# Hybrid attention and gated mixing layer, prompt pass plus paged decode

A Trainium2 kernel in Tile, and a series of changes to it. Each change is traced through the code, then its result is given.

The first phase normalises and transposes the prompt tokens, multiplies them by column units of `w_in` held as `hi` and `lo` float32r parts, and stores queries, keys, values and gate rows in DRAM tiles. The second phase goes head by head: `maxima` finds each query's softmax shift, and `values` forms probabilities with `Exp`, splits them, and multiplies them by the values a few tiles later through `avq`. `merge` interleaves the two generators, gives spare tensor-engine time to `filler`, and runs delayed callbacks through `later` and `pump`. `decode_attention` handles the paged sample tokens as a generator resumed between other work. The tensor engine keeps the order of the code; other instructions are ordered by tracked dependencies and by slots of `s8` (16), `s4` (11), `t2` (10) and the PSUM tags.

## The kernel

This version passes the check below. Parts that the changes do not touch are left out, as marked.

~~~python
from contextlib import ExitStack
import concourse.bass as bass
import concourse.tile as tile
from concourse import bass_utils, mybir
from concourse.masks import make_identity
from concourse._compat import with_exitstack
F32 = mybir.dt.float32
F32R = mybir.dt.float32r
BF16 = mybir.dt.bfloat16
I32 = mybir.dt.int32
AF = mybir.ActivationFunctionType
ALU = mybir.AluOpType
AX = mybir.AxisListType
PSUM = bass.MemoryType.PSUM
DRAM = bass.MemoryType.DRAM
P = 128
SEQ = 2048
D = 1024
KT = D // P
NT = SEQ // P
NH = 8
HD = 64
NG = 4
EPS = 1e-6
SCALE = HD ** -0.5
BIG = 1e30
DB = 8
NPG = 4
D_IN = 3592
OQ, OK, OV, OF = 0, 512, 1024, 1536
OZA, OU, OGV, OZC = 1544, 2056, 2568, 3080
NCP = 2
FILL = 0.42
LAG = 4600.0
AVLAG = 3
WK = 10
FGAP = 3000.0
NSC = 3
NTP = 2
NAV = 2
KB0 = (0, 4, 12, 24)
QCS = (0, 1, 2, 3)
POOLSUM = (1, 3)
MLEAD = 1.5
MOFF = 0.2
ACLAG = 4000.0
DEC = 10
@with_exitstack
def hymba_step(ctx, tc, x_prompt, x_sample, cache_k, cache_v, cache_logf, page_table, g_norm, w_in,
               b_f, g_q, g_k, g_v, w_s, b_s, w_out,
               y_prompt, y_sample, k_prompt, v_prompt, logf_prompt,
               k_sample, v_sample, logf_sample, gv_sample):
    nc = tc.nc
    n_phys = cache_k.shape[1]
    x = x_prompt[0]
    xs = x_sample.rearrange("b s d -> (b s) d")
# ... lines 57 to 70 left out
    const = ctx.enter_context(tc.tile_pool(name="const", bufs=1))
    big = ctx.enter_context(tc.tile_pool(name="big", bufs=16))
    med = ctx.enter_context(tc.tile_pool(name="med", bufs=11))
    wk = ctx.enter_context(tc.tile_pool(name="wk", bufs=WK))
    sm = ctx.enter_context(tc.tile_pool(name="sm", bufs=12))
    dr = ctx.enter_context(tc.tile_pool(name="dr", bufs=1, space=DRAM))
    cnt = [0]
    def tname(t):
        cnt[0] += 1
        return f"{t}_{cnt[0]}"
    def s8(dt=F32, t="s8"):
        return big.tile([P, 2048], dt, tag="s8", name=tname(t))
    def s4(dt=F32, t="s4"):
        return med.tile([P, D], dt, tag="s4", name=tname(t))
    def raw2():
        return med.tile([P, 512], F32, tag="raw", bufs=3, name=tname("raw"))
    def s2(dt=F32, t="s2"):
        return wk.tile([P, 512], dt, tag="t2", name=tname(t))
    def small(n):
        return sm.tile([P, 8], F32, tag="sm", name=tname("sm"))[:, :n]
    pool_of = {}
    def bank(tag, n=512):
        pool, bufs = pool_of[tag]
        return pool.tile([P, n], F32, tag=tag, bufs=bufs, name=tname(tag))
    class Pe:
        clock = 0.0
        waiting = []
        given = 0
    def pe(ns):
        Pe.clock += ns
    def later(ns, fn):
        Pe.given += 1
        Pe.waiting.append((Pe.clock + ns, Pe.given, fn))
        Pe.waiting.sort(key=lambda w_: w_[:2])
    def pump(all_=False):
        while Pe.waiting and (all_ or Pe.waiting[0][0] <= Pe.clock):
            Pe.waiting.pop(0)[2]()
    def mm(out, lhsT, rhs, start, stop, ns):
        nc.tensor.matmul(out, lhsT, rhs, start=start, stop=stop)
        pe(ns)
    def transpose(out, in_, idn):
        nc.tensor.transpose(out, in_, idn)
        pe(109)
    ctx.enter_context(tc.manual_schedule(engines={mybir.EngineType.PE}))
    ident = const.tile([P, P], F32, name="ident")
    make_identity(nc, ident)
    identb = const.tile([P, P], BF16, name="identb")
    nc.vector.tensor_copy(identb, ident)
    maskf = s2(t="maskf")[:, :P]
    nc.gpsimd.memset(maskf, 0.0)
    nc.gpsimd.affine_select(maskf, maskf, pattern=[[-1, P]], compare_op=ALU.is_ge, fill=BIG,
                            base=0, channel_multiplier=1)
    maskb = const.tile([P, 2, P], BF16, name="maskb")
# ... lines 124 to 129 left out
    mhalf = const.tile([P, 8], F32, name="mhalf")
    nc.gpsimd.memset(mhalf, -0.5)
    zero1 = const.tile([P, 1], F32, name="zero1")
    nc.gpsimd.memset(zero1, 0.0)
    pt_sb = const.tile([1, DB * NPG], I32, name="pt_sb")
    nc.gpsimd.dma_start(pt_sb, page_table.rearrange("b n -> (b n)").unsqueeze(0))
    gT = const.tile([P, KT], F32, name="gT")
    nc.scalar.dma_start(gT, g_norm[0].rearrange("(k p) -> p k", p=P), allow_slow_non_contiguous=True)
    gqk = const.tile([P, 2, HD], F32, name="gqk")
# ... lines 139 to 141 left out
    bfb = const.tile([P, NH], F32, name="bfb")
    nc.gpsimd.dma_start(bfb, b_f[0].partition_broadcast(P))
    gvT = const.tile([P, NG], F32, name="gvT")
    nc.gpsimd.dma_start(gvT, g_v[0].rearrange("(g c) -> c g", g=NG), allow_slow_non_contiguous=True)
    bsb = const.tile([P, NG, P], F32, name="bsb")
    nc.gpsimd.dma_start(bsb.rearrange("p g t -> p (g t)"),
                        b_s[0].rearrange("g t -> (g t)").partition_broadcast(P))
    w00 = const.tile([DB, NG], F32, name="w00")
    nc.gpsimd.dma_start(w00, w_s[0][:, 0, 0].partition_broadcast(DB), allow_slow_non_contiguous=True)
    fz_all = const.tile([P, NT, NH], F32, name="fz_all")
    last = const.tile([NH, 4], F32, name="last")
    kbias = const.tile([P, NH, 40], F32, name="kbias")
    qref = const.tile([P, NH, 4], F32, name="qref")
    wst = s4(F32R, "wst").rearrange("s (g t) -> s g t", g=NG)
    hTs = const.tile([P, KT, 40], F32R, name="hTs")
    qk_hi = dr.tile([2 * 512, SEQ], F32, name="qk_hi")
    qk_lo = dr.tile([2 * 512, SEQ], F32, name="qk_lo")
    v_st = dr.tile([SEQ, NH, P], F32, name="v_st")
    mixT = dr.tile([512, SEQ], F32, name="mixT")
    mT = dr.tile([512, SEQ], F32, name="mT")
    zT = dr.tile([512, SEQ], F32, name="zT")
    aT = dr.tile([2, 512, SEQ], F32, name="aT")
    cT = dr.tile([NH, SEQ], F32, name="cT")
    rT = dr.tile([NH, SEQ], F32, name="rT")
    p_s = dr.tile([DB, D_IN], F32, name="p_s")
    q_s = dr.tile([DB, 512], F32, name="q_s")
    ones_d = dr.tile([2, SEQ], F32, name="ones_d")
    mrow = dr.tile([NH, 2, SEQ], F32, name="mrow")
    lastd = dr.tile([NH, 4], F32, name="lastd")
    tiny = dr.tile([3, DB, NH], F32, name="tiny")
    def rstd_of(ss, n, rows, inv_n):
        r = small(n)[:rows]
        nc.gpsimd.tensor_scalar(r, ss, inv_n, EPS, op0=ALU.mult, op1=ALU.add)
        nc.gpsimd.tensor_tensor(r, r, mhalf[:rows, :n], op=ALU.pow)
        return r
    def split(hi, lo, src, eng):
        if eng == "act":
            nc.scalar.copy(hi, src)
        else:
            nc.gpsimd.tensor_scalar(hi, src, 1.0, 0.0, op0=ALU.mult, op1=ALU.add)
        nc.vector.tensor_tensor(lo, src, hi.bitcast(F32), op=ALU.subtract)
    def split_weights(hi, lo, src, g, eng):
        if eng == "act":
            nc.scalar.activation(hi, src, AF.Copy, scale=g)
        else:
            nc.gpsimd.tensor_scalar(hi, src, g, 0.0, op0=ALU.mult, op1=ALU.add)
        nc.vector.scalar_tensor_tensor(lo, src, g, hi.bitcast(F32), op0=ALU.mult, op1=ALU.subtract)
    def log_sigmoid(out, z, rows, n):
# ... lines 190 to 202 left out
        nc.vector.scalar_tensor_tensor(out, z, 0.0, c, op0=ALU.min, op1=ALU.subtract)
    def load_unit(segs, raws=None):
        n = sum(m for _, m in segs)
        out = []
        for k in range(KT):
            if k % 2 == 0:
                hi, lo = (s4(F32R, t)[:, :2 * n].rearrange("p (k f) -> p k f", k=2) for t in ("wh", "wl"))
            raw = (raws[k] if raws else raw2())[:, :n]
            c0 = 0
            for (o, m) in segs:
                nc.sync.dma_start(raw[:, c0:c0 + m], w[k * P:(k + 1) * P, o:o + m])
                c0 += m
            split_weights(hi[:, k % 2], lo[:, k % 2], raw, gT[:, k:k + 1], "pool" if k % 2 else "act")
            out.append((hi[:, k % 2], lo[:, k % 2]))
        return out
    hT = []
    def norm_tile(xa, xv, rows=P):
        nc.sync.dma_start(xv, xa)
        junk = wk.tile([P, D], BF16, tag="t2", name=tname("junk"))[:rows]
        ss = small(1)[:rows]
        nc.scalar.activation(junk, xv, AF.Square, bias=zero1[:rows], accum_out=ss)
        r = rstd_of(ss, 1, rows, 1.0 / D)
        nc.vector.tensor_scalar(xv, xv, r, None, op0=ALU.mult)
        return xv
    xpair = {}
    def norm_prompt(i):
        if i < NT - 2:
            if i % 2 == 0:
                xpair[i // 2] = s8(t="xp")
            xv = xpair[i // 2][:, (i % 2) * D:(i % 2 + 1) * D]
        else:
            xv = s4(t="xt")
        return norm_tile(x[i * P:(i + 1) * P], xv)
# ... lines 236 to 248 left out
    def turn_sample(hv):
        pt = bank("tp")
        for k in range(KT):
            transpose(pt[:, k * DB:(k + 1) * DB], hv[:, k * P:(k + 1) * P], ident[:DB, :DB])
        p3 = pt[:, :KT * DB].rearrange("p (k t) -> p k t", k=KT)
        nc.vector.memset(hTs.bitcast(F32), 0.0)
        split(hTs[:, :, 0:DB], hTs[:, :, 32:32 + DB], p3, "act")
    def tok_products(unit, n, i):
        hi, lo = hT[i // 2]
        t = slice((i % 2) * P, (i % 2 + 1) * P)
        po = bank("acc")
        for k in range(KT):
            wh, wl = unit[k]
            mm(po[:, :n], hi[:, k, t], wh, k == 0, False, n * 0.422)
            mm(po[:, :n], hi[:, k, t], wl, False, False, n * 0.422)
            mm(po[:, :n], lo[:, k, t], wh, False, k == KT - 1, n * 0.422)
            pump()
        return po
    def sample_products(unit, n, segs):
        po = bank("acc")
        for k in range(KT):
            wh, wl = unit[k]
            mm(po[:40, :n], hTs[:, k], wh, k == 0, False, n * 0.422)
            mm(po[:40, :n], hTs[:, k], wl, False, k == KT - 1, n * 0.422)
            pump()
        t = s2()
        nc.scalar.copy(t[:DB, :n], po[32:32 + DB, :n])
        nc.vector.tensor_tensor(t[:DB, :n], t[:DB, :n], po[:DB, :n], op=ALU.add)
        c0 = 0
        for (o, m) in segs:
            nc.gpsimd.dma_start(p_s[:, o:o + m], t[:DB, c0:c0 + m])
            c0 += m
    def normed(src, n, width, rows=P):
        sq = s2(t="sq")[:rows, :n * width]
        nc.scalar.activation(sq, src, AF.Square, bias=zero1[:rows])
        ss = small(n)[:rows]
        nc.vector.tensor_reduce(ss, sq.rearrange("p (n d) -> p n d", n=n), axis=AX.X, op=ALU.add)
        r = rstd_of(ss, n, rows, 1.0 / width)
        o = s2(t="nrm")[:rows]
        ov = o[:, :n * width].rearrange("p (n d) -> p n d", n=n)
        nc.vector.tensor_tensor(ov, src.rearrange("p (n d) -> p n d", n=n),
                                r.unsqueeze(2).to_broadcast([rows, n, width]), op=ALU.mult)
        return o, ov
    def mul_g(ov, a, b, gap, width, rows=P):
        nc.vector.tensor_tensor(ov[:, a:b], ov[:, a:b], gap.unsqueeze(1).to_broadcast([rows, b - a, width]),
                                op=ALU.mult)
    def qkv_tile(u, unit, i):
        po = tok_products(unit, 392 if u == 3 else 384, i)
        t0 = i * P
        hs = list(range(6 * u, 6 * u + 6))
        nq = len([h for h in hs if h < 8])
        nk = len([h for h in hs if 8 <= h < 16])
        nv = len([h for h in hs if h >= 16])
        m = nq + nk
        if m:
            o, ov = normed(po[:, :m * HD], m, HD)
            if nq:
                mul_g(ov, 0, nq, gqk[:, 0], HD)
            if nk:
                mul_g(ov, nq, m, gqk[:, 1], HD)
                h0 = hs[nq] - 8
                nc.sync.dma_start(k_out[t0:t0 + P, h0 * HD:(h0 + nk) * HD], o[:, nq * HD:m * HD])
            cols = m * HD
            f0 = hs[0] * HD
            def turn():
                pt = bank("tp")
                for j in range(m // 2):
                    transpose(pt[:, j * P:(j + 1) * P], o[:, j * P:(j + 1) * P], ident)
                hi, lo = s2(F32R, "qkh")[:, :cols], s2(F32R, "qkl")[:, :cols]
                split(hi, lo, pt[:, :cols], "act")
                for src, dst in ((hi, qk_hi), (lo, qk_lo)):
                    nc.sync.dma_start(dst[f0:f0 + cols, t0:t0 + P].rearrange("(j p) t -> p j t", p=P),
                                      src.rearrange("p (j t) -> p j t", t=P).bitcast(F32))
            later(LAG, turn)
        if nv:
            c0 = m * HD
            h0 = hs[m] - 16
            vo = s2(t="vo")
            nc.scalar.copy(vo[:, :nv * HD], po[:, c0:c0 + nv * HD])
            nc.sync.dma_start(v_out[t0:t0 + P, h0 * HD:(h0 + nv) * HD], vo[:, :nv * HD])
            for a in range(0, nv, 4):
                b = min(nv, a + 4)
                sv = s2(F32R, "vs")[:, :(b - a) * P].rearrange("p (n e) -> p n e", e=P)
                pv = po[:, c0 + a * HD:c0 + b * HD].rearrange("p (n d) -> p n d", d=HD)
                split(sv[:, :, :HD], sv[:, :, HD:], pv, "act")
                nc.sync.dma_start(v_st[t0:t0 + P, h0 + a:h0 + b], sv.bitcast(F32))
        if u == 3:
            nc.vector.tensor_tensor(fz_all[:, i], po[:, 384:392], bfb, op=ALU.add)
    def gv_tile(unit, i):
# ... lines 338 to 341 left out
        def mix():
# ... lines 343 to 356 left out
            nc.sync.dma_start(mixT[:, i * P:(i + 1) * P].rearrange("(g c) t -> c g t", c=P), mx3)
        later(LAG, mix)
    def feat_steps(po, unit, f0, cp):
        for cc in range(2):
            hi, lo = hT[2 * cp + cc]
            pv = po[:, cc * 256:(cc + 1) * 256]
            for k in range(KT):
# ... lines 364 to 367 left out
                mm(pv, b, hi[:, k], False, k == KT - 1, 109)
                yield 327
    def run_steps(g):
        for n, _ in enumerate(g):
            pump()
            if n % DEC == DEC - 1:
                next(dgen, None)
    def twice_silu(po):
        th, sz = s2(t="th"), s2(t="sz")
        nc.scalar.activation(th, po, AF.Tanh, bias=zero1, scale=0.5)
        nc.vector.scalar_tensor_tensor(sz, th, 1.0, po, op0=ALU.add, op1=ALU.mult)
        return sz
    def cols_of(t, f, cp):
        return t[f * P:(f + 1) * P, cp * 512:(cp + 1) * 512]
    def u_steps(unit, f0, f, cp, tag):
        mx = s2(t="mxu")
        nc.sync.dma_start(mx, cols_of(mixT, f, cp))
        po = bank(tag)
        yield from feat_steps(po, unit, f0, cp)
        nc.vector.scalar_tensor_tensor(mx, mx, 0.5, po, op0=ALU.mult, op1=ALU.mult)
        return mx
    def zc_steps(unit, f0, f, cp, tag, mx):
        po = bank(tag)
        yield from feat_steps(po, unit, f0, cp)
        sz = twice_silu(po)
        nc.gpsimd.tensor_tensor(mx, mx, sz, op=ALU.mult)
        nc.sync.dma_start(cols_of(mT, f, cp), mx)
    def za_steps(unit, f0, f, cp, tag):
        po = bank(tag)
        yield from feat_steps(po, unit, f0, cp)
        nc.sync.dma_start(cols_of(zT, f, cp), twice_silu(po))
    def uz_steps(uu, fu, uc, fc, f, cp, tag):
        mx = yield from u_steps(uu, fu, f, cp, tag)
        yield from zc_steps(uc, fc, f, cp, tag, mx)
    def gates():
        css = []
        on = s2(t="on")[:8]
        nc.vector.memset(on, 1.0)
        nc.sync.dma_start(ones_d.rearrange("r (n t) -> (r n) t", n=4), on)
        ones8 = s2(t="ones8")[:NH]
        nc.vector.memset(ones8, 1.0)
        lf = s2(t="lf")[:, :NT * NH]
        log_sigmoid(lf, fz_all.rearrange("p n h -> p (n h)"), P, NT * NH)
        lf3 = lf.rearrange("p (n h) -> p n h", h=NH)
        nc.sync.dma_start(lf_out.rearrange("(n p) h -> p n h", p=P), lf3, allow_slow_non_contiguous=True)
        def turn():
            for b in range(4):
                pt = bank("tp")
                for j in range(4):
                    transpose(pt[:NH, j * P:(j + 1) * P], lf3[:, 4 * b + j], ident)
                lT, cs = s2(t="lT")[:NH], s2(t="cs")[:NH]
                nc.scalar.copy(lT, pt[:NH])
                nc.vector.tensor_tensor_scan(cs, ones8, lT, 0.0 if b == 0 else last[:, b - 1:b],
                                             op0=ALU.mult, op1=ALU.add)
                nc.vector.tensor_copy(last[:, b:b + 1], cs[:, 511:512])
                nc.sync.dma_start(cT[:, b * 512:(b + 1) * 512], cs)
                css.append(cs)
            later(8000, turn_back)
        def turn_back():
            nc.sync.dma_start(lastd, last)
            nc.vector.memset(qref, 0.0)
            nc.sync.dma_start(qref[:, :, 1:4], lastd[:, 0:3].partition_broadcast(P),
                              allow_slow_non_contiguous=True)
            pt = bank("tp")
            for n in range(NT):
                transpose(pt[:, n * NH:(n + 1) * NH], css[n // 4][:, (n % 4) * P:(n % 4 + 1) * P], ident[:NH, :NH])
            cK = pt[:, :NT * NH].rearrange("p (n h) -> p h n", h=NH)
            for c in range(4):
                o, n = KB0[c], 4 * c + 4
                nc.vector.tensor_tensor(kbias[:, :, o:o + n], qref[:, :, c:c + 1].to_broadcast([P, NH, n]),
                                        cK[:, :, :n], op=ALU.subtract)
        later(8000, turn)
    B = DB
    BH = DB * NH
    am_s = dr.tile([B, D], F32, name="am_s")
    z_s = dr.tile([B, 512], F32, name="z_s")
    o_s = dr.tile([B, 512], F32, name="o_s")
    def silu2(z):
        th = s2(t="th")[:B]
        nc.scalar.activation(th, z, AF.Tanh, bias=zero1[:B], scale=0.5)
        nc.vector.scalar_tensor_tensor(th, th, 1.0, z, op0=ALU.add, op1=ALU.mult)
        return th
    def from_ps(o, n=512):
        t = s2(t="ps")[:B, :n]
        nc.sync.dma_start(t, p_s[:, o:o + n])
        return t
    def decode_gate():
        gvn, _ = normed(from_ps(OGV), NG, P, rows=B)
        gvb = s2(t="gvb")[:B]
        nc.sync.dma_start(gvb, g_v[0].partition_broadcast(B))
        nc.vector.tensor_tensor(gvn, gvn, gvb, op=ALU.mult)
        nc.sync.dma_start(gvs_out, gvn)
        m2 = s2(t="m2")[:B]
        m3 = m2.rearrange("p (g c) -> p g c", g=NG)
        nc.vector.tensor_tensor(m3, gvn.rearrange("p (g c) -> p g c", g=NG),
                                w00.unsqueeze(2).to_broadcast([B, NG, P]), op=ALU.mult)
        nc.vector.tensor_tensor(m3, m3, bsb[:B, :, 0:1].to_broadcast([B, NG, P]), op=ALU.add)
        nc.vector.scalar_tensor_tensor(m2, m2, 0.5, from_ps(OU), op0=ALU.mult, op1=ALU.mult)
        nc.vector.tensor_tensor(m2, m2, silu2(from_ps(OZC)), op=ALU.mult)
        nc.sync.dma_start(am_s[:, 512:], m2)
        nc.sync.dma_start(z_s, silu2(from_ps(OZA)))
    def decode_qk():
        nc.sync.dma_start(vs_out, p_s[:, OV:OV + 512])
        qk = []
        for (gi, o) in ((0, OQ), (1, OK)):
            t, ov = normed(from_ps(o), NH, HD, rows=B)
            mul_g(ov, 0, NH, gqk[:B, gi], HD, rows=B)
            qk.append(t)
        qn, kn = qk
        nc.sync.dma_start(ks_out, kn)
        nc.sync.dma_start(q_s, qn)
        t = s2(t="qk")[:B]
        nc.vector.tensor_tensor(t, qn, kn, op=ALU.mult)
        sself = small(NH)[:B]
        nc.vector.tensor_reduce(sself, t.rearrange("p (n d) -> p n d", n=NH), axis=AX.X, op=ALU.add)
        nc.sync.dma_start(tiny[1], sself)
        fz2 = from_ps(OF, NH)
        nc.vector.tensor_tensor(fz2, fz2, bfb[:B], op=ALU.add)
        lf2 = s2(t="lf2")[:B, :NH]
        log_sigmoid(lf2, fz2, B, NH)
        nc.sync.dma_start(lfs_out, lf2)
        nc.sync.dma_start(tiny[0], lf2)
    dmas = [None, None]
    def page_loads(b, g, jobs):
        prev = dmas.pop(0)
        at = pt_sb[0:1, b * NPG + g:b * NPG + g + 1]
        with (tc.issue_after(prev.ins) if prev is not None else ExitStack()):
            reg = nc.sync.value_load(at, min_val=0, max_val=n_phys - 1)
        for src, dst in jobs:
            ins = nc.sync.dma_start(dst, src[bass.ds(reg, 1)].rearrange("o p f -> (o p) f"))
        dmas.append(ins)
    def decode_attention():
        keep = s4(t="keep")
        lfp, sc, prT = (keep[:, i * NPG * BH:(i + 1) * NPG * BH].rearrange("p (n m) -> p n m", n=NPG)
                        for i in range(3))
        for b in range(B):
            qb = s2(t="qb")
            nc.sync.dma_start(qb, q_s[b].partition_broadcast(P))
            for g in range(NPG):
                kb = s2(t="kb")
                hs = slice(b * NH, (b + 1) * NH)
                page_loads(b, g, [(ck, kb), (clf, lfp[:, g, hs])])
                nc.gpsimd.tensor_tensor(kb, kb, qb, op=ALU.mult)
                nc.vector.tensor_reduce(sc[:, g, hs], kb.rearrange("p (n d) -> p n d", n=NH), axis=AX.X, op=ALU.add)
                if g % 2:
                    yield
        yield
        one, lfT, cc = (s2(t=t)[:BH] for t in ("one", "lfT", "cc"))
        nc.vector.memset(one, 1.0)
        pt = bank("tp")
        for g in range(NPG):
            transpose(pt[:BH, g * P:(g + 1) * P], lfp[:, g], ident)
        nc.scalar.copy(lfT, pt[:BH])
        nc.vector.tensor_tensor_scan(cc, one, lfT, 0.0, op0=ALU.mult, op1=ALU.add)
        pt = bank("tp")
        for g in range(NPG):
            transpose(pt[:BH, g * P:(g + 1) * P], sc[:, g], ident)
        lg = s2(t="lg")[:BH]
        nc.vector.tensor_tensor(lg, cc, pt[:BH], op=ALU.add)
        own = small(8)[:BH]
        nc.sync.dma_start(own[:, 0:1], tiny[0].rearrange("b (h o) -> (b h) o", o=1))
        nc.sync.dma_start(own[:, 1:2], tiny[1].rearrange("b (h o) -> (b h) o", o=1))
        nc.vector.tensor_tensor(own[:, 0:1], own[:, 0:1], own[:, 1:2], op=ALU.add)
        nc.vector.tensor_tensor(own[:, 0:1], own[:, 0:1], cc[:, 511:512], op=ALU.add)
        nc.vector.tensor_reduce(own[:, 2:3], lg, axis=AX.X, op=ALU.min)
        nc.vector.tensor_tensor(own[:, 2:3], own[:, 2:3], own[:, 0:1], op=ALU.min)
        nc.scalar.activation(lg, lg, AF.Exp, bias=own[:, 2:3], scale=-1.0, accum_out=own[:, 3:4])
        nc.scalar.activation(own[:, 4:5], own[:, 0:1], AF.Exp, bias=own[:, 2:3], scale=-1.0)
        nc.vector.tensor_tensor(own[:, 5:6], own[:, 3:4], own[:, 4:5], op=ALU.add)
        nc.vector.reciprocal(own[:, 6:7], own[:, 5:6])
        nc.vector.tensor_scalar(lg, lg, own[:, 6:7], None, op0=ALU.mult)
        nc.vector.tensor_tensor(own[:, 7:8], own[:, 4:5], own[:, 6:7], op=ALU.mult)
        nc.sync.dma_start(tiny[2].rearrange("b (h o) -> (b h) o", o=1), own[:, 7:8])
        yield
        yield
        pt = bank("tp")
        for g in range(NPG):
            transpose(pt[:, g * BH:(g + 1) * BH], lg[:, g * P:(g + 1) * P], ident[:BH, :BH])
        nc.scalar.copy(prT, pt[:, :NPG * BH].rearrange("p (n m) -> p n m", n=NPG))
        onef, oner = keep[:, 768:776], const.tile([P, 8], F32R, name="oner")
        nc.vector.memset(onef, 1.0)
        nc.vector.tensor_copy(oner, onef)
        yield
        for b in range(B):
            hs = slice(b * NH, (b + 1) * NH)
            vs = []
            for g in range(NPG):
                vb = s2(t="vb")
                page_loads(b, g, [(cv, vb)])
                v3 = vb.rearrange("p (n d) -> p n d", n=NH)
                nc.gpsimd.tensor_tensor(v3, v3, prT[:, g, hs].unsqueeze(2).to_broadcast([P, NH, HD]), op=ALU.mult)
                vs.append(vb)
                if g % 2:
                    nc.gpsimd.tensor_tensor(vs[0], vs[0], vs.pop(), op=ALU.add)
                    if g == 3:
                        nc.gpsimd.tensor_tensor(vs[0], vs[0], vs.pop(), op=ALU.add)
                    yield
            hi, lo = s2(F32R, "vh"), s2(F32R, "vl")
            split(hi, lo, vs[0], "pool")
            def summed(b=b, hi=hi, lo=lo):
                po = bank("tp")
                mm(po[:8], oner, hi, True, False, 216)
                mm(po[:8], oner, lo, False, True, 216)
                t = s2(t="ob")[:1]
                nc.scalar.copy(t, po[:1])
                nc.sync.dma_start(o_s[b:b + 1], t)
            later(8000, summed)
    def decode_out():
        am = s4(t="am")[:B]
        a2 = am[:, :512]
        nc.sync.dma_start(am[:, 512:], am_s[:, 512:])
        prs = small(NH)[:B]
        nc.sync.dma_start(prs, tiny[2])
        nc.vector.tensor_tensor(a2.rearrange("p (n d) -> p n d", n=NH),
# ... lines 582 to 589 left out
    def out_sample(am):
# ... lines 591 to 600 left out
        for f in range(2):
            po = bank("acc")
            for k in range(KT):
                wh, wl = (t[:, f * 512:(f + 1) * 512] for t in wo_hl[k])
                mm(po[:40], amT[:, k], wh, k == 0, False, 216)
                mm(po[:40], amT[:, k], wl, False, k == KT - 1, 216)
            t = s2(t="so")[:B]
            nc.scalar.copy(t, po[32:32 + B])
            nc.vector.tensor_tensor(t, t, po[:B], op=ALU.add)
            xf = xys[:, f * 512:(f + 1) * 512]
            nc.vector.tensor_tensor(xf, t, xf, op=ALU.add)
        nc.sync.dma_start(ys, xys)
    SEGS = [[(0, 384)], [(384, 384)], [(768, 384)], [(1152, 392)],
            [(OGV, 512)], [(OU, 256), (OZC, 256)], [(OU + 256, 256), (OZC + 256, 256)], [(OZA, 512)]]
    WID = [sum(m for _, m in s) for s in SEGS]
    order = [3, 0, 1, 2, 4, 5, 6, 7]
    dgen = decode_attention()
    with ExitStack() as p1:
        psa = p1.enter_context(tc.tile_pool(name="psa", bufs=2, space=PSUM, reuse_waits="tile"))
        pool_of.update(acc=(psa, 4), tp=(psa, 2), pm=(psa, 2))
        normd = {0: norm_prompt(0)}
        raws = [s8(t="wraw") for _ in range(2)]
        units = {order[0]: load_unit(SEGS[order[0]], [raws[k // 4][:, (k % 4) * 512:(k % 4 + 1) * 512]
                                                      for k in range(KT)])}
# ... lines 625 to 627 left out
        nc.gpsimd.dma_start(wsr3, w_s[0].rearrange("g t s -> t g s"))
        nc.gpsimd.affine_select(wsr3, wsr3, pattern=[[0, NG], [-1, P]], compare_op=ALU.is_ge, fill=0.0,
                                base=0, channel_multiplier=1)
        def mix_weights():
            wsp = bank("tp")
            for g in range(NG):
                transpose(wsp[:, g * P:(g + 1) * P], wsr[:, g * P:(g + 1) * P], ident)
            wsp3 = wsp.rearrange("s (g t) -> s g t", g=NG)
            split(wst[:, :, :P], wst[:, :, P:], wsp3, "act")
        for pos, u in enumerate(order):
            unit = units.pop(u)
            nxt = order[pos + 1] if pos + 1 < len(order) else None
            if u <= 4:
                for i in range(NT):
                    if pos == 0:
                        if i == 0:
                            turn_tile(0, normd.pop(0))
                        if i + 2 < NT:
                            normd[i + 2] = norm_prompt(i + 2)
                        elif i + 2 == NT:
                            normd["s"] = norm_tile(xs, s4(t="xt")[:DB], DB)
                        if i + 1 < NT:
                            turn_tile(i + 1, normd.pop(i + 1))
                        else:
                            turn_sample(normd.pop("s"))
                        if i == 3:
                            mix_weights()
                    if u <= 3:
                        qkv_tile(u, unit, i)
                    else:
                        gv_tile(unit, i)
                    if i == (NT - 1 if pos == 0 else 7) and nxt is not None:
                        units[nxt] = load_unit(SEGS[nxt])
                sample_products(unit, WID[u], SEGS[u])
                if u == 3:
                    gates()
                if u == 2:
                    decode_qk()
            else:
                sample_products(unit, WID[u], SEGS[u])
                for cp in range(NCP):
                    if u < 7:
                        for f in range(2):
                            run_steps(uz_steps(unit, f * P, unit, 256 + f * P, 2 * (u - 5) + f, cp, "acc"))
                    else:
                        for f in range(4):
                            run_steps(za_steps(unit, f * P, f, cp, "acc"))
                    if u == 7 and cp == 0:
                        decode_gate()
                    if cp == 1 and nxt is not None:
                        units[nxt] = load_unit(SEGS[nxt])
        pump(all_=True)
    p2 = ctx.enter_context(ExitStack())
    psb = p2.enter_context(tc.tile_pool(name="psb", bufs=1, space=PSUM, reuse_waits="tile"))
    pool_of.update(sc=(psb, NSC), tp=(psb, NTP), av=(psb, NAV), fl=(psb, 1))
    def fill_weights(o):
        hi, lo = (s4(F32R, t).rearrange("p (k f) -> p k f", k=KT) for t in ("fh", "fl"))
        for half in range(2):
            raw = raw2().rearrange("p (k f) -> p k f", k=4)
            nc.sync.dma_start(raw, w[half * 512:(half + 1) * 512, o:o + P].rearrange("(k p) f -> p k f", p=P))
            for k in range(4):
                kk = 4 * half + k
                nc.gpsimd.tensor_scalar(raw[:, k], raw[:, k], gT[:, kk:kk + 1], 0.0, op0=ALU.mult, op1=ALU.add)
            sl = slice(4 * half, 4 * half + 4)
            nc.gpsimd.tensor_scalar(hi[:, sl], raw, 1.0, 0.0, op0=ALU.mult, op1=ALU.add)
            nc.gpsimd.tensor_tensor(lo[:, sl], raw, hi[:, sl].bitcast(F32), op=ALU.subtract)
        return [(hi[:, k], lo[:, k]) for k in range(KT)]
    def filler():
        jobs = [(o + f * P, f) for f in range(4) for o in (OZA, OU, OZC)] if NCP < 4 else []
        nxt = fill_weights(jobs[0][0]) if jobs else None
        mxs = {}
        for n, (o, f) in enumerate(jobs):
# ... lines 700 to 702 left out
            for cp in range(NCP, 4):
                if n % 3 == 0:
                    yield from za_steps(unit, 0, f, cp, "fl")
                elif n % 3 == 1:
                    mxs[cp] = yield from u_steps(unit, 0, f, cp, "fl")
                else:
                    yield from zc_steps(unit, 0, f, cp, "fl", mxs.pop(cp))
                yield 0
    fgen = filler()
    debt, hold = [0.0], [0.0]
    def fill(ns):
        debt[0] += ns
        while debt[0] > 0 and Pe.clock >= hold[0]:
            got = next(fgen, None)
            if got is None:
                return
            if got == 0:
                hold[0] = Pe.clock + FGAP
            debt[0] -= got
    def load_head(h):
        k1, nb, k2, vst = s8(F32R, "k1"), s8(t="nb"), s8(F32R, "k2"), s8(F32R, "vst")
        b = 512 + h * HD
        nc.sync.dma_start(k1[:HD].bitcast(F32), qk_hi[b:b + HD])
        nc.sync.dma_start(k1[HD:].bitcast(F32), qk_lo[b:b + HD])
        q1 = load_hi(h, 0)
        nc.sync.dma_start(nb, cT[h].partition_broadcast(P))
        nc.sync.dma_start(k2[:HD].bitcast(F32), qk_hi[b:b + HD])
        nc.sync.dma_start(k2[HD:HD + 2].bitcast(F32), ones_d)
        v3 = vst.rearrange("p (n e) -> p n e", e=P)
        nc.sync.dma_start(v3.bitcast(F32), v_st[:, h].rearrange("(n p) e -> p n e", p=P))
        return dict(h=h, k1=k1, k2=k2, nb=nb, vst=v3, q1=q1)
    def pieces(nk):
        n = (nk + 511) // 512
        if nk % n == 0 and (nk // n) % 2 == 0 and nk // n >= 256:
            return [(a * (nk // n), nk // n) for a in range(n)]
        return [(a * 512, min(512, nk - a * 512)) for a in range(n)]
    def load_queries(h, c):
        t = s4(F32R, "q2")
        a, cs = h * HD, slice(c * 512, (c + 1) * 512)
        nc.sync.dma_start(t[:HD, :512].bitcast(F32), qk_hi[a:a + HD, cs])
        nc.sync.dma_start(t[HD:, :512].bitcast(F32), qk_hi[a:a + HD, cs])
        nc.sync.dma_start(t[:HD, 512:].bitcast(F32), qk_lo[a:a + HD, cs])
        nc.sync.dma_start(t[HD:HD + 2, 512:].bitcast(F32), mrow[h, :, cs])
        return t
    def load_hi(h, c):
        t = s4(F32R, "q1")
        a, cs = h * HD, slice(c * 1024, (c + 1) * 1024)
        nc.sync.dma_start(t[:HD].bitcast(F32), qk_hi[a:a + HD, cs])
        nc.sync.dma_start(t[HD:].bitcast(F32), qk_hi[a:a + HD, cs])
        return t
    def maxima(hd):
        h = hd["h"]
        mn = sm.tile([P, NT], F32, tag="mn", bufs=2, name=tname("mn"))
        for c in range(2):
            q = hd["q1"]
            if c == 0:
                hd["q1"] = load_hi(h, 1)
            for i in range(8 * c, 8 * c + 8):
                part = small(4)
                cut = pieces((i + 1) * P)
                for n, (c0, m) in enumerate(cut):
                    sp = bank("tp")[:, :m]
                    end = n == len(cut) - 1
                    mm(sp, q[:, (i % 8) * P:(i % 8 + 1) * P], hd["k1"][:, c0:c0 + m], True, not end, max(m, 256) * 0.422)
                    if end:
                        mm(sp[:, m - P:], identb, maskb[:, 0], False, True, 56)
                    nc.vector.tensor_tensor_reduce(out=sp, in0=sp, in1=hd["nb"][:, c0:c0 + m], scale=1.0,
                                                   scalar=(3.0e38 if n == 0 else part[:, n - 1:n]),
                                                   op0=ALU.add, op1=ALU.min,
                                                   accum_out=mn[:, i:i + 1] if end else part[:, n:n + 1])
                    yield m * 0.422
        md = sm.tile([P, NT], F32, tag="md", bufs=2, name=tname("md"))
        mx = sm.tile([P, 2, NT], F32R, tag="mx", bufs=2, name=tname("mx"))
        nc.gpsimd.tensor_tensor(md.rearrange("p (c n) -> p c n", c=4), qref[:, h].unsqueeze(2).to_broadcast([P, 4, 4]),
                                mn.rearrange("p (c n) -> p c n", c=4), op=ALU.subtract)
        nc.gpsimd.tensor_scalar(mx[:, 0], md, 1.0, 0.0, op0=ALU.mult, op1=ALU.add)
        nc.gpsimd.tensor_tensor(mx[:, 1], md, mx[:, 0].bitcast(F32), op=ALU.subtract)
        def turn():
            pt = bank("tp")
            transpose(pt[:2 * NT, :P], mx.rearrange("p r n -> p (r n)").bitcast(F32), ident)
            t = s2(t="mt")[:2 * NT, :P]
            nc.scalar.copy(t, pt[:2 * NT, :P])
            nc.sync.dma_start(mrow[h].rearrange("r (n p) -> (r n) p", p=P), t)
        later(2500, turn)
    avq = []
    def run_av(keep):
        while len(avq) > keep:
            avq.pop(0)()
    due = {}
    def flush(slot, fn=None):
        if slot in due and fn in (None, due[slot]):
            due.pop(slot)()
    def values(hd):
        h = hd["h"]
        pump(all_=True)
        rs = sm.tile([P, NT], F32, tag="rs", bufs=2, name=tname("rs"))
        nxt = load_queries(h, QCS[0])
        for at, c in enumerate(QCS):
            q = nxt
            if at < 3:
                nxt = load_queries(h, QCS[at + 1])
            acc = aux[:, (at % 2) * 512:(at % 2 + 1) * 512]
            st = {}
            for kt in range(4 * c + 4):
                n0 = max(0, kt - 4 * c) * P
                ns = max(512 - n0, 256) * 0.422
                sp = bank("sc")
                ks = slice(kt * P, (kt + 1) * P)
                mm(sp[:, n0:], hd["k1"][:, ks], q[:, n0:512], True, False, ns)
                if kt >= 4 * c:
                    mm(sp[:, n0:n0 + P], identb, maskb[:, 1], False, False, 56)
                mm(sp[:, n0:], hd["k2"][:HD + 2, ks], q[:HD + 2, 512 + n0:], False, True, ns)
                if kt == 0:
                    flush(at % 2)
                p = acc if kt == 0 else s2(t="p")
                nc.scalar.activation(p[:, n0:], sp[:, n0:], AF.Exp, bias=kbias[:, h, KB0[c] + kt:KB0[c] + kt + 1], scale=-1.0)
                hi, lo = s2(F32R, "ph"), s2(F32R, "pl")
                split(hi[:, n0:], lo[:, n0:], p[:, n0:], "act")
                if kt > 0:
                    (nc.gpsimd if c in POOLSUM else nc.vector).tensor_tensor(acc[:, n0:], acc[:, n0:], p[:, n0:], op=ALU.add)
                def step(kt=kt, hi=hi, lo=lo, n0=n0, ns=ns, acc=acc, c=c, st=st, at=at):
                    if kt == 0:
                        st["av"] = bank("av")
                    av, fin = st["av"], kt == 4 * c + 3
                    mm(av[:, n0:], hd["vst"][:, kt], hi[:, n0:], kt == 0, False, ns)
                    mm(av[:, n0:], hd["vst"][:, kt], lo[:, n0:], False, fin, ns)
                    if fin:
                        t = s2(t="at")
                        nc.scalar.copy(t, av)
                        for e in range(2):
                            o = h * HD
                            nc.sync.dma_start(aT[e, o:o + HD, c * 512:(c + 1) * 512], t[e * HD:(e + 1) * HD])
                        def add_up():
                            pt = bank("tp")
                            for j in range(4):
                                transpose(pt[:, j * P:(j + 1) * P], acc[:, j * P:(j + 1) * P], ident)
                            nc.vector.tensor_reduce(rs[:, 4 * c:4 * c + 4], pt.rearrange("p (j k) -> p j k", j=4),
                                                    axis=AX.X, op=ALU.add)
                        due[at % 2] = add_up
                        later(ACLAG, lambda: flush(at % 2, add_up))
                avq.append(step)
                c0 = Pe.clock
                run_av(AVLAG)
                yield 2 * ns + Pe.clock - c0
        def done():
            nc.vector.reciprocal(rs, rs)
            pt = bank("tp")
            transpose(pt[:NT, :P], rs, ident)
            t = s2(t="rt")[:NT, :P]
            nc.scalar.copy(t, pt[:NT, :P])
            nc.sync.dma_start(rT[h].rearrange("(n p) -> n p", p=P), t)
        avq.append(lambda: later(ACLAG + 3000, done))
    MT = 17408 * 0.422
    VT = 17408 * 0.422 * 4
    def merge(vg, mg, ratio):
        vdone = mdone = 0.0
        while vg or mg:
            if mg and (not vg or mdone / MT <= (vdone / VT - MOFF) * MLEAD):
                c = next(mg, None)
                if c is None:
                    mg = None
                    continue
                mdone += c
            else:
                c = next(vg, None)
                if c is None:
                    vg = None
                    continue
                vdone += c
            fill(c * ratio)
            pump()
    heads = {0: load_head(0)}
    aux = s8(t="aux")
    for _ in dgen:
        pass
    merge(None, maxima(heads[0]), 2.0)
    for h in range(NH):
        hd = heads.pop(h)
        if h + 1 < NH:
            heads[h + 1] = load_head(h + 1)
        merge(values(hd), maxima(heads[h + 1]) if h + 1 < NH else None, FILL)
    run_av(0)
    pump(all_=True)
    hold[0] = 0.0
    while next(fgen, None) is not None:
        pass
    p2.close()
    psc = ctx.enter_context(tc.tile_pool(name="psc", bufs=1, space=PSUM, reuse_waits="tile"))
    pool_of.update(acc=(psc, 5), tp=(psc, 3))
    wo_hl = []
    for k in range(KT):
        if k < 7:
            t = s8(F32R, "wo")
            hi, lo = t[:, :D], t[:, D:]
        else:
            hi, lo = s4(F32R, "woh"), s4(F32R, "wol")
        for b in range(2):
# ... lines 900 to 903 left out
    def rows_of(t, t0):
        return t[:, t0:t0 + P].rearrange("(k p) t -> p k t", p=P)
# ... lines 906 to 946 left out
_INS = ['x_prompt', 'x_sample', 'cache_k', 'cache_v', 'cache_logf', 'page_table', 'g_norm', 'w_in',
        'b_f', 'g_q', 'g_k', 'g_v', 'w_s', 'b_s', 'w_out']
_OUTS = [((1, 2048, 1024), 'float32'), ((8, 1, 1024), 'float32'), ((1, 1, 2048, 8, 64), 'float32'),
         ((1, 1, 2048, 8, 64), 'float32'), ((1, 1, 2048, 8), 'float32'), ((1, 8, 1, 8, 64), 'float32'),
         ((1, 8, 1, 8, 64), 'float32'), ((1, 8, 1, 8), 'float32'), ((1, 8, 1, 4, 128), 'float32')]
def kernel(**inputs):
# ... lines 953 to 959 left out
    for name in _INS:
        a = _np.ascontiguousarray(inputs[name])
        arrays[f"in_{name}_dram"] = a
        args.append(nc.dram_tensor(f"in_{name}_dram", a.shape, _mybir.dt.from_np(a.dtype), kind="ExternalInput").ap())
    for i, (shape, dtype) in enumerate(_OUTS):
        dt = _mybir.dt.from_np(_np.dtype(dtype))
        args.append(nc.dram_tensor(f"out_{i}_dram", shape, dt, kind="ExternalOutput").ap())
# ... lines 967 to 971 left out
~~~

## The check

Each version is built for the chip and then run in the instruction-level simulator with its race detector on. The run must end, and the outputs must be finite and agree with the reference within bounds. A version can fail by a data race (a PSUM bank conflict among them), a semaphore race, a deadlock, NaN or inf, wrong values, a read of memory that it has not written, or a refusal by the build. The simulator fills memory that was never written with NaN and refuses most reads of bytes that still belong to an earlier tile. Tile gives a tile its slot at its first write; tiles of one tag take their slots in the order in which the code first writes them, while other ready work may be reordered; a deadlock over slots is found when the kernel is built.

## Change 1, to the kernel above

~~~diff
--- before.py
+++ after.py
@@ -771,19 +771,25 @@
                                                    op0=ALU.add, op1=ALU.min,
                                                    accum_out=mn[:, i:i + 1] if end else part[:, n:n + 1])
                     yield m * 0.422
-        md = sm.tile([P, NT], F32, tag="md", bufs=2, name=tname("md"))
-        mx = sm.tile([P, 2, NT], F32R, tag="mx", bufs=2, name=tname("mx"))
-        nc.gpsimd.tensor_tensor(md.rearrange("p (c n) -> p c n", c=4), qref[:, h].unsqueeze(2).to_broadcast([P, 4, 4]),
-                                mn.rearrange("p (c n) -> p c n", c=4), op=ALU.subtract)
-        nc.gpsimd.tensor_scalar(mx[:, 0], md, 1.0, 0.0, op0=ALU.mult, op1=ALU.add)
-        nc.gpsimd.tensor_tensor(mx[:, 1], md, mx[:, 0].bitcast(F32), op=ALU.subtract)
+                if i % 4 == 3:
+                    shifts(h, i // 4, mn)
+    shifted = set()
+    def shifts(h, c, mn):
+        mx = sm.tile([P, 2, 4], F32R, tag="mx", bufs=2, name=tname("mx"))
+        m4 = mn[:, 4 * c:4 * c + 4]
+        md = small(4)
+        nc.vector.tensor_scalar(md, m4, -1.0, qref[:, h, c:c + 1], op0=ALU.mult, op1=ALU.add)
+        nc.vector.tensor_copy(mx[:, 0], md)
+        nc.vector.tensor_tensor(mx[:, 1], md, mx[:, 0].bitcast(F32), op=ALU.subtract)
         def turn():
+            shifted.add((h, c))
             pt = bank("tp")
-            transpose(pt[:2 * NT, :P], mx.rearrange("p r n -> p (r n)").bitcast(F32), ident)
-            t = s2(t="mt")[:2 * NT, :P]
-            nc.scalar.copy(t, pt[:2 * NT, :P])
-            nc.sync.dma_start(mrow[h].rearrange("r (n p) -> (r n) p", p=P), t)
-        later(2500, turn)
+            transpose(pt[:8, :P], mx.rearrange("p r n -> p (r n)").bitcast(F32), ident)
+            t = s2(t="mt")[:8, :P]
+            nc.scalar.copy(t, pt[:8, :P])
+            for r in range(2):
+                nc.sync.dma_start(mrow[h, r, c * 512:(c + 1) * 512].rearrange("(n p) -> n p", p=P), t[4 * r:4 * r + 4])
+        later(1500, turn)
     avq = []
     def run_av(keep):
         while len(avq) > keep:
~~~

The change computes the softmax shifts per group of four query tiles in a new `shifts` function, on the vector engine, and writes `mrow` one 512-column chunk at a time. Two things are to be checked: whether each `turn` reads its `mx` tile before a later group needs that one of the two slots, and whether every chunk of `mrow` is written, in the right row order, before `load_queries` reads it.

`shifts` writes one `mx` tile per group and leaves its transpose to `later(1500, turn)`; the tag has `bufs=2`. The shortest gap to the next group is tiles `i` = 4 to 7: 640 + 768 + 896 + 1024 = 3328 columns, 1404 ns, and four 56 ns mask products, 1628 ns in all. `merge` calls `pump()` after the last of their yields, so group 0's `turn` is issued before group 1's `mx` is written. Groups 2 and 3 are longer, and `values` runs `pump(all_=True)` between heads. At most one `mx` awaits its transpose when another is written.

`shifts` is called at `i` = 3, 7, 11 and 15, so `c` covers 0 to 3, four chunks of 512 in 2048. The pattern `"p r n -> p (r n)"` puts `r` = 0 in rows 0 to 3 and `r` = 1 in rows 4 to 7, which `t[4 * r:4 * r + 4]` sends to `mrow[h, r]`. `merge` exhausts `maxima(heads[h])` before `values` of that head starts, and `values` begins with `pump(all_=True)`. All eight writes precede `load_queries` in the code, and the tracked dependency holds the reads behind them.

Verdict: it passes the check.

Result: the version passed the check.

## Change 2, to the kernel above

~~~diff
--- before.py
+++ after.py
@@ -44,7 +44,7 @@
 MLEAD = 1.5
 MOFF = 0.2
 ACLAG = 4000.0
-DEC = 10
+DEC = 7
 @with_exitstack
 def hymba_step(ctx, tc, x_prompt, x_sample, cache_k, cache_v, cache_logf, page_table, g_norm, w_in,
                b_f, g_q, g_k, g_v, w_s, b_s, w_out,
@@ -368,10 +368,8 @@
                 mm(pv, b, hi[:, k], False, k == KT - 1, 109)
                 yield 327
     def run_steps(g):
-        for n, _ in enumerate(g):
+        for _ in g:
             pump()
-            if n % DEC == DEC - 1:
-                next(dgen, None)
     def twice_silu(po):
         th, sz = s2(t="th"), s2(t="sz")
         nc.scalar.activation(th, po, AF.Tanh, bias=zero1, scale=0.5)
@@ -488,13 +486,14 @@
         nc.sync.dma_start(lfs_out, lf2)
         nc.sync.dma_start(tiny[0], lf2)
     dmas = [None, None]
-    def page_loads(b, g, jobs):
+    def page_loads(b, half, jobs):
         prev = dmas.pop(0)
-        at = pt_sb[0:1, b * NPG + g:b * NPG + g + 1]
-        with (tc.issue_after(prev.ins) if prev is not None else ExitStack()):
-            reg = nc.sync.value_load(at, min_val=0, max_val=n_phys - 1)
-        for src, dst in jobs:
-            ins = nc.sync.dma_start(dst, src[bass.ds(reg, 1)].rearrange("o p f -> (o p) f"))
+        for g in range(2):
+            at = pt_sb[0:1, b * NPG + 2 * half + g:b * NPG + 2 * half + g + 1]
+            with (tc.issue_after(prev.ins) if prev is not None else ExitStack()):
+                reg = nc.sync.value_load(at, min_val=0, max_val=n_phys - 1)
+            for src, dst in jobs:
+                ins = nc.sync.dma_start(dst(g), src[bass.ds(reg, 1)].rearrange("o p f -> (o p) f"))
         dmas.append(ins)
     def decode_attention():
         keep = s4(t="keep")
@@ -503,15 +502,17 @@
         for b in range(B):
             qb = s2(t="qb")
             nc.sync.dma_start(qb, q_s[b].partition_broadcast(P))
-            for g in range(NPG):
-                kb = s2(t="kb")
-                hs = slice(b * NH, (b + 1) * NH)
-                page_loads(b, g, [(ck, kb), (clf, lfp[:, g, hs])])
-                nc.gpsimd.tensor_tensor(kb, kb, qb, op=ALU.mult)
-                nc.vector.tensor_reduce(sc[:, g, hs], kb.rearrange("p (n d) -> p n d", n=NH), axis=AX.X, op=ALU.add)
-                if g % 2:
-                    yield
+            for half in range(2):
+                kb = s4(t="kb")
+                page_loads(b, half, [(ck, lambda g: kb[:, g * 512:(g + 1) * 512]),
+                                     (clf, lambda g: lfp[:, 2 * half + g, b * NH:(b + 1) * NH])])
+                k3 = kb.rearrange("p (g f) -> p g f", g=2)
+                nc.gpsimd.tensor_tensor(k3, k3, qb.unsqueeze(1).to_broadcast([P, 2, 512]), op=ALU.mult)
+                nc.vector.tensor_reduce(sc[:, 2 * half:2 * half + 2, b * NH:(b + 1) * NH],
+                                        kb.rearrange("p (g n d) -> p g n d", g=2, n=NH), axis=AX.X, op=ALU.add)
+                yield
         yield
+        run_av(0)
         one, lfT, cc = (s2(t=t)[:BH] for t in ("one", "lfT", "cc"))
         nc.vector.memset(one, 1.0)
         pt = bank("tp")
@@ -549,21 +550,19 @@
         nc.vector.tensor_copy(oner, onef)
         yield
         for b in range(B):
-            hs = slice(b * NH, (b + 1) * NH)
-            vs = []
-            for g in range(NPG):
-                vb = s2(t="vb")
-                page_loads(b, g, [(cv, vb)])
-                v3 = vb.rearrange("p (n d) -> p n d", n=NH)
-                nc.gpsimd.tensor_tensor(v3, v3, prT[:, g, hs].unsqueeze(2).to_broadcast([P, NH, HD]), op=ALU.mult)
-                vs.append(vb)
-                if g % 2:
-                    nc.gpsimd.tensor_tensor(vs[0], vs[0], vs.pop(), op=ALU.add)
-                    if g == 3:
-                        nc.gpsimd.tensor_tensor(vs[0], vs[0], vs.pop(), op=ALU.add)
-                    yield
+            vbs = []
+            for half in range(2):
+                vb = s4(t="vb")
+                page_loads(b, half, [(cv, lambda g: vb[:, g * 512:(g + 1) * 512])])
+                v4 = vb.rearrange("p (g n d) -> p g n d", g=2, n=NH)
+                pr = prT[:, 2 * half:2 * half + 2, b * NH:(b + 1) * NH]
+                nc.gpsimd.tensor_tensor(v4, v4, pr.unsqueeze(3).to_broadcast([P, 2, NH, HD]), op=ALU.mult)
+                nc.gpsimd.tensor_tensor(vb[:, :512], vb[:, :512], vb[:, 512:], op=ALU.add)
+                vbs.append(vb[:, :512])
+                yield
+            nc.gpsimd.tensor_tensor(vbs[0], vbs[0], vbs[1], op=ALU.add)
             hi, lo = s2(F32R, "vh"), s2(F32R, "vl")
-            split(hi, lo, vs[0], "pool")
+            split(hi, lo, vbs[0], "pool")
             def summed(b=b, hi=hi, lo=lo):
                 po = bank("tp")
                 mm(po[:8], oner, hi, True, False, 216)
@@ -614,7 +613,6 @@
             [(OGV, 512)], [(OU, 256), (OZC, 256)], [(OU + 256, 256), (OZC + 256, 256)], [(OZA, 512)]]
     WID = [sum(m for _, m in s) for s in SEGS]
     order = [3, 0, 1, 2, 4, 5, 6, 7]
-    dgen = decode_attention()
     with ExitStack() as p1:
         psa = p1.enter_context(tc.tile_pool(name="psa", bufs=2, space=PSUM, reuse_waits="tile"))
         pool_of.update(acc=(psa, 4), tp=(psa, 2), pm=(psa, 2))
@@ -661,8 +659,6 @@
                 sample_products(unit, WID[u], SEGS[u])
                 if u == 3:
                     gates()
-                if u == 2:
-                    decode_qk()
             else:
                 sample_products(unit, WID[u], SEGS[u])
                 for cp in range(NCP):
@@ -672,8 +668,8 @@
                     else:
                         for f in range(4):
                             run_steps(za_steps(unit, f * P, f, cp, "acc"))
-                    if u == 7 and cp == 0:
-                        decode_gate()
+                    if cp == 0 and u != 6:
+                        (decode_qk if u == 5 else decode_gate)()
                     if cp == 1 and nxt is not None:
                         units[nxt] = load_unit(SEGS[nxt])
         pump(all_=True)
@@ -854,6 +850,7 @@
         avq.append(lambda: later(ACLAG + 3000, done))
     MT = 17408 * 0.422
     VT = 17408 * 0.422 * 4
+    tiles = [0]
     def merge(vg, mg, ratio):
         vdone = mdone = 0.0
         while vg or mg:
@@ -869,12 +866,14 @@
                     vg = None
                     continue
                 vdone += c
+                tiles[0] += 1
+                if tiles[0] % DEC == 0:
+                    next(dgen, None)
             fill(c * ratio)
             pump()
     heads = {0: load_head(0)}
     aux = s8(t="aux")
-    for _ in dgen:
-        pass
+    dgen = decode_attention()
     merge(None, maxima(heads[0]), 2.0)
     for h in range(NH):
         hd = heads.pop(h)
~~~

The change moves `decode_attention` from the projection loop into `merge`, resumes it every `DEC` value tiles, and loads cache pages in pairs into `s4` tiles. Two things are to be checked: whether `merge` resumes `dgen` often enough to finish `o_s` before the output stage reads it, and whether the eleven `s4` slots hold `keep`, `kb` and `vb` beside `q1`, `q2`, `fh` and `fl`.

`values` yields 4 + 8 + 12 + 16 = 40 times per head, 320 in all, so `tiles[0] % DEC == 0` resumes `dgen` 45 times. `decode_attention` yields 16 times in the key loop, once after it, twice after `tiny[2]`, once after `oner` and 16 times in the value loop. The 37th resume, at tile 259, therefore adds the last `vbs` pair and queues the eighth `summed`. Later `pump()` calls, and `pump(all_=True)` before `p2.close()`, issue it, so all eight rows of `o_s` are written before the output stage.

In `s4`, `maxima` needs two `q1`, `values` needs `q` and `nxt`, the filler's `unit` and `nxt` pairs take four, and `keep` one: nine. Each `kb` is multiplied and reduced before the next yield. Two `vb` live together in `vbs`, and both are dead after `split(hi, lo, vbs[0], "pool")`, before the next `b` writes one. The total is eleven. In `t2`, `run_av(0)` issues the three queued steps, freeing six `ph` and `pl` tiles ahead of `one`, `lfT`, `cc` and `lg`.

Verdict: it passes the check.

Result: the version passed the check.

## Change 3, on top of change 2

~~~diff
--- before.py
+++ after.py
@@ -30,7 +30,7 @@
 OQ, OK, OV, OF = 0, 512, 1024, 1536
 OZA, OU, OGV, OZC = 1544, 2056, 2568, 3080
 NCP = 2
-FILL = 0.42
+FILL = 0.85
 LAG = 4600.0
 AVLAG = 3
 WK = 10
@@ -43,7 +43,6 @@
 POOLSUM = (1, 3)
 MLEAD = 1.5
 MOFF = 0.2
-ACLAG = 4000.0
 DEC = 7
 @with_exitstack
 def hymba_step(ctx, tc, x_prompt, x_sample, cache_k, cache_v, cache_logf, page_table, g_norm, w_in,
@@ -95,13 +94,10 @@
     class Pe:
         clock = 0.0
         waiting = []
-        given = 0
     def pe(ns):
         Pe.clock += ns
     def later(ns, fn):
-        Pe.given += 1
-        Pe.waiting.append((Pe.clock + ns, Pe.given, fn))
-        Pe.waiting.sort(key=lambda w_: w_[:2])
+        Pe.waiting.append((Pe.clock + ns, len(Pe.waiting), fn))
     def pump(all_=False):
         while Pe.waiting and (all_ or Pe.waiting[0][0] <= Pe.clock):
             Pe.waiting.pop(0)[2]()
@@ -541,6 +537,7 @@
         nc.sync.dma_start(tiny[2].rearrange("b (h o) -> (b h) o", o=1), own[:, 7:8])
         yield
         yield
+        run_av(0)
         pt = bank("tp")
         for g in range(NPG):
             transpose(pt[:, g * BH:(g + 1) * BH], lg[:, g * P:(g + 1) * P], ident[:BH, :BH])
@@ -816,7 +813,7 @@
                 split(hi[:, n0:], lo[:, n0:], p[:, n0:], "act")
                 if kt > 0:
                     (nc.gpsimd if c in POOLSUM else nc.vector).tensor_tensor(acc[:, n0:], acc[:, n0:], p[:, n0:], op=ALU.add)
-                def step(kt=kt, hi=hi, lo=lo, n0=n0, ns=ns, acc=acc, c=c, st=st, at=at):
+                def step(kt=kt, hi=hi, lo=lo, n0=n0, ns=ns, acc=acc, c=c, st=st):
                     if kt == 0:
                         st["av"] = bank("av")
                     av, fin = st["av"], kt == 4 * c + 3
@@ -828,14 +825,11 @@
                         for e in range(2):
                             o = h * HD
                             nc.sync.dma_start(aT[e, o:o + HD, c * 512:(c + 1) * 512], t[e * HD:(e + 1) * HD])
-                        def add_up():
-                            pt = bank("tp")
-                            for j in range(4):
-                                transpose(pt[:, j * P:(j + 1) * P], acc[:, j * P:(j + 1) * P], ident)
-                            nc.vector.tensor_reduce(rs[:, 4 * c:4 * c + 4], pt.rearrange("p (j k) -> p j k", j=4),
-                                                    axis=AX.X, op=ALU.add)
-                        due[at % 2] = add_up
-                        later(ACLAG, lambda: flush(at % 2, add_up))
+                        pt = bank("tp")
+                        for j in range(4):
+                            transpose(pt[:, j * P:(j + 1) * P], acc[:, j * P:(j + 1) * P], ident)
+                        nc.vector.tensor_reduce(rs[:, 4 * c:4 * c + 4], pt.rearrange("p (j k) -> p j k", j=4),
+                                                axis=AX.X, op=ALU.add)
                 avq.append(step)
                 c0 = Pe.clock
                 run_av(AVLAG)
@@ -847,7 +841,7 @@
             t = s2(t="rt")[:NT, :P]
             nc.scalar.copy(t, pt[:NT, :P])
             nc.sync.dma_start(rT[h].rearrange("(n p) -> n p", p=P), t)
-        avq.append(lambda: later(ACLAG + 3000, done))
+        avq.append(lambda: later(2000, done))
     MT = 17408 * 0.422
     VT = 17408 * 0.422 * 4
     tiles = [0]
~~~

The change turns `Pe.waiting` into a first-in-first-out list, sums `acc` inside `step` instead of in a delayed `add_up`, about doubles `FILL`, and adds a `run_av(0)`. Two things are to be checked: whether callbacks queued behind a longer wait still run before the slots they hold are needed, and whether each half of `aux` is transposed before a later chunk's first `Exp` overwrites it.

The second phase queues waits of 2500 (`turn`), 2000 (`done`) and 8000 (`summed`), and `values` opens every head with `pump(all_=True)`. `turn` holds one `mx` per head, of two, and is emptied there. `done` for head h is queued in head h + 1 and issued before head h + 2 writes `rs`: two live, `bufs=2`. No wait exceeds 8000, so nothing ahead of `summed` delays it; thirteen tiles carry at least 8640 ns of products, and the next `vh` and `vl` come fourteen tiles on. In the projections, `gates` is due at 8000 and the first `qkv_tile` callback at 3889 + 4600 = 8489. `turn_back` is due near 18,000, and the callback behind it near 18,700. Slots are released in time.

`acc` is half `at % 2` of `aux`. The final `step` is appended after the last add to `acc`, and `run_av(AVLAG)` leaves three entries, so it is popped by the next chunk's third tile. Every chunk has at least four tiles. The transposes thus precede chunk `at + 2`'s `Exp` in the code, and that write waits for them.

Verdict: it passes the check.

Result: the version passed the check.

## Change 4, on top of change 3

~~~diff
--- before.py
+++ after.py
@@ -94,10 +94,13 @@
     class Pe:
         clock = 0.0
         waiting = []
+        given = 0
     def pe(ns):
         Pe.clock += ns
     def later(ns, fn):
-        Pe.waiting.append((Pe.clock + ns, len(Pe.waiting), fn))
+        Pe.given += 1
+        Pe.waiting.append((Pe.clock + ns, Pe.given, fn))
+        Pe.waiting.sort(key=lambda w_: w_[:2])
     def pump(all_=False):
         while Pe.waiting and (all_ or Pe.waiting[0][0] <= Pe.clock):
             Pe.waiting.pop(0)[2]()
@@ -781,10 +784,6 @@
     def run_av(keep):
         while len(avq) > keep:
             avq.pop(0)()
-    due = {}
-    def flush(slot, fn=None):
-        if slot in due and fn in (None, due[slot]):
-            due.pop(slot)()
     def values(hd):
         h = hd["h"]
         pump(all_=True)
@@ -805,8 +804,6 @@
                 if kt >= 4 * c:
                     mm(sp[:, n0:n0 + P], identb, maskb[:, 1], False, False, 56)
                 mm(sp[:, n0:], hd["k2"][:HD + 2, ks], q[:HD + 2, 512 + n0:], False, True, ns)
-                if kt == 0:
-                    flush(at % 2)
                 p = acc if kt == 0 else s2(t="p")
                 nc.scalar.activation(p[:, n0:], sp[:, n0:], AF.Exp, bias=kbias[:, h, KB0[c] + kt:KB0[c] + kt + 1], scale=-1.0)
                 hi, lo = s2(F32R, "ph"), s2(F32R, "pl")
~~~

The change restores the sorting of `Pe.waiting` by due time with a `given` counter, and removes `due`, `flush` and the call at `kt == 0`. Two things are to be checked: whether each `acc` half is read by its transposes in `step` before `values` writes it again without `flush`, and whether every callback that overtakes an earlier one finds its inputs written and its slots available.

Nothing fills `due` in the version it starts from, so the removed `flush(at % 2)` did nothing. Chunks have 4, 8, 12 and 16 tiles, and `avq` keeps three entries. A chunk's final `step`, with its four transposes of `acc`, is popped by the third tile of the following chunk, or by the second across heads, where the `done` entry also sits in `avq`. The same half is next written at `kt == 0` of chunk `at + 2`, after at least four tiles, so that `Exp` is tracked behind the transposes.

The sort key is due time, then `given`, so equal waits keep their order. The first `qkv_tile` `turn` is queued 3889 ns after `gates`, so with its wait of 4600 it stays behind that wait of 8000, while `turn` (2500) or `done` (2000) can pass `summed` (8000). Their inputs are complete: `o` and `mx` are written before `later`, and the four `rs` reductions precede `done` in `avq`. `turn_back` is queued only by its own `turn`. Outputs go to separate tiles such as `mrow`, `rT` and `o_s`. Each second-phase callback empties its `tp` bank and sends its `t2` tile by DMA before another starts, so one that runs sooner leaves no slot held for those it passes.

Verdict: it passes the check.

Result: the version passed the check.

## Change 5, on top of change 1

~~~diff
--- before.py
+++ after.py
@@ -33,6 +33,7 @@
 FILL = 0.42
 LAG = 4600.0
 AVLAG = 3
+NPAIR = 5
 WK = 10
 FGAP = 3000.0
 NSC = 3
@@ -40,11 +41,12 @@
 NAV = 2
 KB0 = (0, 4, 12, 24)
 QCS = (0, 1, 2, 3)
-POOLSUM = (1, 3)
-MLEAD = 1.5
-MOFF = 0.2
+POOLSUM = (0, 1, 2, 3)
+AHEAD = 0.6
+QLEAD = 4
+PRE = 2.0
 ACLAG = 4000.0
-DEC = 10
+DEC = 6
 @with_exitstack
 def hymba_step(ctx, tc, x_prompt, x_sample, cache_k, cache_v, cache_logf, page_table, g_norm, w_in,
                b_f, g_q, g_k, g_v, w_s, b_s, w_out,
@@ -652,6 +654,8 @@
                             turn_sample(normd.pop("s"))
                         if i == 3:
                             mix_weights()
+                    if u == 4 and i == 4:
+                        decode_qk()
                     if u <= 3:
                         qkv_tile(u, unit, i)
                     else:
@@ -661,8 +665,6 @@
                 sample_products(unit, WID[u], SEGS[u])
                 if u == 3:
                     gates()
-                if u == 2:
-                    decode_qk()
             else:
                 sample_products(unit, WID[u], SEGS[u])
                 for cp in range(NCP):
@@ -676,6 +678,8 @@
                         decode_gate()
                     if cp == 1 and nxt is not None:
                         units[nxt] = load_unit(SEGS[nxt])
+        for _ in dgen:
+            pass
         pump(all_=True)
     p2 = ctx.enter_context(ExitStack())
     psb = p2.enter_context(tc.tile_pool(name="psb", bufs=1, space=PSUM, reuse_waits="tile"))
@@ -737,6 +741,9 @@
             return [(a * (nk // n), nk // n) for a in range(n)]
         return [(a * 512, min(512, nk - a * 512)) for a in range(n)]
     def load_queries(h, c):
+        while (h, c) not in shifted:
+            if next(mgen, None) is None:
+                pump(all_=True)
         t = s4(F32R, "q2")
         a, cs = h * HD, slice(c * 512, (c + 1) * 512)
         nc.sync.dma_start(t[:HD, :512].bitcast(F32), qk_hi[a:a + HD, cs])
@@ -795,21 +802,23 @@
         while len(avq) > keep:
             avq.pop(0)()
     due = {}
+    nt = [0]
+    qload = {}
     def flush(slot, fn=None):
         if slot in due and fn in (None, due[slot]):
             due.pop(slot)()
     def values(hd):
         h = hd["h"]
-        pump(all_=True)
         rs = sm.tile([P, NT], F32, tag="rs", bufs=2, name=tname("rs"))
-        nxt = load_queries(h, QCS[0])
         for at, c in enumerate(QCS):
-            q = nxt
-            if at < 3:
-                nxt = load_queries(h, QCS[at + 1])
-            acc = aux[:, (at % 2) * 512:(at % 2 + 1) * 512]
+            q = qload.pop((h, c))
+            acc = accs[at % 2]
             st = {}
             for kt in range(4 * c + 4):
+                if kt == 4 * c + 4 - QLEAD:
+                    to = (h, QCS[at + 1]) if at < 3 else (h + 1, QCS[0])
+                    if to[0] < NH:
+                        qload[to] = load_queries(*to)
                 n0 = max(0, kt - 4 * c) * P
                 ns = max(512 - n0, 256) * 0.422
                 sp = bank("sc")
@@ -822,7 +831,9 @@
                     flush(at % 2)
                 p = acc if kt == 0 else s2(t="p")
                 nc.scalar.activation(p[:, n0:], sp[:, n0:], AF.Exp, bias=kbias[:, h, KB0[c] + kt:KB0[c] + kt + 1], scale=-1.0)
-                hi, lo = s2(F32R, "ph"), s2(F32R, "pl")
+                pair = ring[nt[0] % NPAIR]
+                nt[0] += 1
+                hi, lo = pair[:, :512], pair[:, 512:]
                 split(hi[:, n0:], lo[:, n0:], p[:, n0:], "act")
                 if kt > 0:
                     (nc.gpsimd if c in POOLSUM else nc.vector).tensor_tensor(acc[:, n0:], acc[:, n0:], p[:, n0:], op=ALU.add)
@@ -860,33 +871,38 @@
         avq.append(lambda: later(ACLAG + 3000, done))
     MT = 17408 * 0.422
     VT = 17408 * 0.422 * 4
-    def merge(vg, mg, ratio):
-        vdone = mdone = 0.0
-        while vg or mg:
-            if mg and (not vg or mdone / MT <= (vdone / VT - MOFF) * MLEAD):
-                c = next(mg, None)
-                if c is None:
-                    mg = None
-                    continue
-                mdone += c
-            else:
-                c = next(vg, None)
-                if c is None:
-                    vg = None
-                    continue
-                vdone += c
-            fill(c * ratio)
-            pump()
-    heads = {0: load_head(0)}
-    aux = s8(t="aux")
-    for _ in dgen:
-        pass
-    merge(None, maxima(heads[0]), 2.0)
+    heads = {}
+    def all_maxima():
+        for h in range(NH):
+            yield from maxima(heads[h])
+    mgen = all_maxima()
+    heads[0] = load_head(0)
+    aux = s8(F32R, "aux")
+    ring = [aux[:, :D], aux[:, D:]] + [s4(F32R, "pair") for _ in range(NPAIR - 2)]
+    accs = [s2(t="acc") for _ in range(2)]
+    mdone = 0.0
+    while mdone < AHEAD * MT:
+        c = next(mgen)
+        mdone += c
+        fill(c * PRE)
+        pump()
+    qload[0, QCS[0]] = load_queries(0, QCS[0])
     for h in range(NH):
-        hd = heads.pop(h)
         if h + 1 < NH:
             heads[h + 1] = load_head(h + 1)
-        merge(values(hd), maxima(heads[h + 1]) if h + 1 < NH else None, FILL)
+        vdone = 0.0
+        for c in values(heads[h]):
+            vdone += c
+            fill(c * FILL)
+            pump()
+            while mdone / MT < min(h + vdone / VT + AHEAD, NH):
+                m = next(mgen, None)
+                if m is None:
+                    mdone = NH * MT
+                    break
+                mdone += m
+                fill(m * FILL)
+                pump()
     run_av(0)
     pump(all_=True)
     hold[0] = 0.0
~~~

The change drives `maxima` from one generator running ahead of `values`, keeps split probabilities in a fixed `ring`, prefetches queries through `qload`, and drains `dgen` in the first phase. Two things are to be checked: whether `mgen` writes each `mrow` chunk before `load_queries` reads it and enters only loaded heads, and whether the eleven `s4` slots hold the ring's pairs beside `q1`, `q2`, `fh` and `fl`.

`shifted` gains a chunk only in `turn`, which also writes that part of `mrow`. The tightest load is (0, 3), at chunk 2's `kt == 8`. After eighteen tiles `vdone / VT` is 0.41, so the target passes 1 and `shifts` is called; two more tiles cost 1728 ns against its 1500. `heads[h + 1]` is set before the target passes h + 1. In `s4`, three ring pairs, two `q1`, two `q2` and four filler tiles make eleven. Both places hold.

The sixteen `s8` slots decide. Filler jobs keep reading `hT[4]` to `hT[7]`, eight tiles. `load_head(0)` and `load_head(1)` write four each; only then is `aux` first written, by `nc.scalar.copy(hi, src)` of value tile 0. Head 0's `nb` is still needed, because about 38% of its maxima is unissued.

The tensor engine keeps code order. Tile 0's `step`, popped in the fourth tile, stands ahead of the last maxima products, issued after the seventeenth. `step` waits for `aux`, `aux` waits for a slot, and the last readers of `nb` and the other fifteen holders wait behind `step`.

Verdict: it deadlocks.

Result: the version deadlocked.

~~~text
DeadlockException: Deadlock detected!
Tile raw_1358_8368 (needed by I-8369, InstDMACopy from kernel.py::691) is waiting for a slot of tag 'raw' of pool 'med' (bufs=3); all of that tag's slots are held by raw_1236_7796, raw_1237_7804, raw_1357_8360.
Tile aux_1126_7363 (needed by I-7622, InstTensorCopy from kernel.py::181) is waiting for a slot of tag 's8' of pool 'big' (bufs=16); all of that tag's slots are held by hh_103_649, hh_124_770, hh_145_891, hh_167_1013, hl_104_650, hl_125_771, hl_146_892, hl_168_1014, k1_1121_7350, k1_1195_7598, k2_1123_7352, k2_1197_7600, nb_1122_7351, nb_1196_7599, vst_1124_7353, vst_1198_7601.
If the tiles on a line above must be live at the same time, raise bufs= for their tag or give some of them another tag.
  line 989, in kernel: with _tile.TileContext(nc, schedule_with_timeline_sim=True) as tc:
~~~
